# A change to a kernel

A Trainium2 kernel in raw Bass for eight cores. Each change is traced through the code before it is run; then its result is given, and at the end why.

## The inputs

From the reference program:

~~~python
D_MODEL = 1024
BATCH = 1
SEQ = 1024
DEPTH = 1
CHUNK = 64
NORM_EPS = 1e-6
NEG_INF = -1e30
SWA_HEADS = 8
SWA_KV_HEADS = 2
SWA_HEAD_DIM = 64
SWA_WINDOW = 128
SWA_WINDOW_CHUNKS = SWA_WINDOW // CHUNK
DIFF_HEADS = 4
DIFF_HEAD_DIM = 64
DIFF_Q_BLOCK = 128
A_Q = SWA_HEADS * SWA_HEAD_DIM
A_KV = SWA_KV_HEADS * SWA_HEAD_DIM
B_QK = DIFF_HEADS * 2 * DIFF_HEAD_DIM
B_V = DIFF_HEADS * 2 * DIFF_HEAD_DIM
N_BRANCHES = 2
GATE_W = N_BRANCHES * D_MODEL
SPLIT_WIDTHS = (A_Q, A_KV, A_KV, B_QK, B_QK, B_V, GATE_W)
IN_WIDTH = sum(SPLIT_WIDTHS)
PEER_HEADS = 8
PEER_N_KEYS = 128
PEER_EXPERTS = PEER_N_KEYS * PEER_N_KEYS
PEER_QUERY_DIM = 256
PEER_HALF = PEER_QUERY_DIM // 2
PEER_TOPK = 16
PEER_TOKEN_BLOCK = 128
kernel_name = "hybrid_swa_sink_diffattn_peer_block"
_drawn_inputs = setup_inputs
def setup_inputs(seed: int = 0) -> dict:
    key = jax.random.key(seed)
    ks = jax.random.split(key, 18)
    D = D_MODEL
    nrm = lambda k, shape, s: jax.random.normal(k, shape, jnp.float32) * s
    return {
        "x": nrm(ks[0], (BATCH, SEQ, D), 1.0),
        "norm_mix_g": 1.0 + nrm(ks[1], (DEPTH, D), 0.02),
        "w_in": nrm(ks[2], (DEPTH, D, IN_WIDTH), D ** -0.5),
        "gate_bias": nrm(ks[3], (DEPTH, GATE_W), 0.1),
        "sinks": nrm(ks[4], (DEPTH, SWA_HEADS), 0.5),
        "diff_lambda": nrm(ks[5], (DEPTH, 4, DIFF_HEAD_DIM), 0.1),
        "diff_subln_g": 1.0 + nrm(ks[6], (DEPTH, 2 * DIFF_HEAD_DIM), 0.02),
        "w_up_a": nrm(ks[7], (DEPTH, A_Q, D), A_Q ** -0.5),
        "w_up_b": nrm(ks[8], (DEPTH, B_V, D), B_V ** -0.5),
        "w_out": nrm(ks[9], (DEPTH, D, D), D ** -0.5),
        "norm_ffn_g": 1.0 + nrm(ks[10], (DEPTH, D), 0.02),
        "peer_wq": nrm(ks[11], (DEPTH, D, PEER_HEADS * PEER_QUERY_DIM), D ** -0.5),
        "peer_subkeys": nrm(ks[12], (DEPTH, PEER_HEADS, 2, PEER_N_KEYS, PEER_HALF), PEER_HALF ** -0.5),
        "peer_u": nrm(ks[13], (DEPTH, PEER_EXPERTS, D), D ** -0.5),
        "peer_v": nrm(ks[14], (DEPTH, PEER_EXPERTS, D), PEER_HEADS ** -0.5),
        "norm_final_g": 1.0 + nrm(ks[15], (D,), 0.02),
    }
def setup_inputs(seed=0):
    import zlib
    import numpy as np
    out = dict(_drawn_inputs(seed))
    spreads = {}
    factors = {'sinks': 6.239, 'diff_subln_g': 3.192, 'norm_final_g': 8.196, 'norm_ffn_g': 3.649}
    for name, (base, spread) in spreads.items():
        noise = np.random.default_rng([zlib.crc32(name.encode()), seed]).standard_normal(out[name].shape)
        drawn = base * np.exp(spread * noise) if base else spread * noise
        out[name] = __import__('jax').numpy.asarray(drawn.astype(out[name].dtype))
    for name, factor in factors.items():
        out[name] = (out[name] * factor).astype(out[name].dtype)
    return out
~~~

## The kernel

This version passes the check below. Parts that the changes do not touch are left out, as marked.

~~~python
import numpy as np
import concourse.bass as bass
from concourse import mybir
from concourse.alu_op_type import AluOpType as ALU
F32 = mybir.dt.float32
F32R = mybir.dt.float32r
U32 = mybir.dt.uint32
ACT = mybir.ActivationFunctionType
AX = mybir.AxisListType
CORES = 8
P = 128
D = 1024
T = 1024
KT = D // P
SLOTS = T // P
WC = 256
CHUNK, HD = 64, 64
EPS = 1e-6
LAMBDA_INIT = 0.2
SWA_HEADS, DIFF_HEADS = 8, 4
QA, KA, VA, QB, KB, VB, GL = 0, 512, 640, 768, 1280, 1792, 2304
PH, NK, TOPK = 8, 128, 16
EXPERTS = NK * NK
PICKS = PH * TOPK
SHORT = TOPK // 2
CANDS = TOPK + (TOPK - 1) * SHORT
LOWEST = -3.0e38
CHUNKS = ([("V", 0), ("Q", 0), ("Q", 1), ("Q", 2), ("Q", 3), ("SW", 0), ("V", 1), ("K", 0), ("K", 1)]
          + [("G", c) for c in range(8)] + [("U", c) for c in range(4)] + [("O", c) for c in range(4)]
          + [("W", h) for h in range(PH)])
NUMBER = {c: n for n, c in enumerate(CHUNKS)}
LATE = NUMBER["G", 0]
SPLIT = [n for n, (kind, _) in enumerate(CHUNKS) if kind not in "UW"]
SPLIT_KB = [64, 80, 96, 8]
RAW_KB = [128, 136, 144, 24, 32, 40, 48, 112, 120, 80]
EARLY_RAW = 3
LATE_RAW = [0, 1, 2, 3, 0, 1, 4, 5, 6, 2, 3, 0, 1, 4, 5, 6, 7, 8, 2, 3, 0, 1, 4, 9]
KEYS = [(0, 0), (0, 1), (1, 0), (1, 1), (2, 0), (3, 0), (2, 1), (3, 1)]
NEAR_USED = KEYS.index((3, 0)) + 1
def split_slot(n):
    if n < LATE:
        return n % 3 if n < NUMBER["K", 0] else 1 - (n - NUMBER["K", 0])
    return (1, 3, 0)[(SPLIT.index(n) - LATE) % 3]
def before_split(n):
    before = [m for m in SPLIT if m < n and split_slot(m) == split_slot(n)]
    return before[-1] if before else None
def raw_slot(n):
    if n < LATE:
        return n % EARLY_RAW
    return LATE_RAW[n - LATE]
def raw_loads(n):
    return 16 * sum(raw_slot(m) == raw_slot(n) for m in range(n + 1))
Q_BANKS = (4, 5, 0, 6)
RSTD_GROUPS = [slice(0, 2), slice(2, SLOTS)]
FOURS = PICKS // 4 - 3
_sizes = [4] * FOURS + [2, 2] + [1] * (PICKS - 4 * FOURS - 4)
GROUPS = [(sum(_sizes[:i]), sum(_sizes[:i + 1])) for i in range(len(_sizes))]
GROUP_OF = [i for i, (a, b) in enumerate(GROUPS) for _ in range(a, b)]
ROW_KB = [56, 112, 152, 160, 168, 64, 72, 88, 8, 16, 120, 24, 32, 40]
ROWS, NEW_ROWS = len(ROW_KB), 11
DIAGS = 4
FRONT = [("gain", 0), ("low", 0), ("split_first", 0), ("gain", 1), ("split_first", 1), ("low", 1), ("gain", 2)]
_between = {
    4: [("square", 0)],
    5: [("split", 1), ("split", 2), ("square", 1), ("rstd", 0), ("value_out", 0)]}
for _s in range(SLOTS):
    FRONT += [("value", 0, _s)]
    if _s + 3 < SLOTS:
        FRONT += [("gain", _s + 3)]
    if _s + 2 < SLOTS:
        FRONT += [("low", _s + 2)]
    FRONT += _between.get(_s, [])
_O = NUMBER["O", 0]
FRONT += [
# ... lines 75 to 105 left out
BACK = []
# ... lines 107 to 121 left out
def used_wait(eng, sems, n):
    kind, c = CHUNKS[n]
    sem, value = {"V": ("v_sum", 4 * c + 4), "Q": ("q_sum", c + 1), "SW": ("swa_kv_sum", 1), "K": ("k_sum", 4 * c + 4),
                  "G": ("gate_sum", c + 1), "U": ("up_sum", c + 1), "O": ("out_sum", c + 1),
                  "W": ("q2_sum", c + 1)}[kind]
    eng.wait_ge(sems[sem], value)
def f32(ap):
    return ap.bitcast(F32)
def rep(ap, axis, n):
    ap = ap.unsqueeze(axis)
    return ap.broadcast_to([n if a == axis else c for a, c in enumerate(ap.shape)])
def three_pass(nc, out, ah, al, bh, bl, first, last):
    nc.tensor.matmul(out, ah, bh, start=first, stop=False)
    nc.tensor.matmul(out, ah, bl, start=False, stop=False)
    return nc.tensor.matmul(out, al, bh, start=False, stop=last)
def build_program(nc):
    def dram(name, shape, kind="ExternalInput"):
        return nc.dram_tensor(name, shape, F32, kind=kind).ap()
# ... lines 140 to 144 left out
    experts = dram("experts", (EXPERTS, 2 * D))
# ... lines 146 to 154 left out
    out_d = dram("out", (P, D), "ExternalOutput")
    def at(name, kb, shape, dtype=F32):
        return nc.alloc_sbuf_tensor_at(name, shape, dtype, offset=16512 + int(kb * 1024))
    bank = nc.alloc_psum_tensor("banks", [P, 8, 512], F32)
# ... lines 159 to 187 left out
    bias = at("gate_bias_sb", 180, [P, 2 * D])
# ... lines 189 to 198 left out
    gain_final = at("gain_final", 203, [P, D])
    rows = [at(f"expert_rows{s}", kb, [P, 2 * D]) for s, kb in enumerate(ROW_KB)]
    y = at("y", 100, [P, D])
    q2T = [at(f"q2T{u}", 192 + u, [P, 2, P]) for u in range(2)]
# ... lines 203 to 208 left out
    expert, gate_w, hidden, act, act_w = (
        at(n, kb, [P, PICKS], U32 if n == "expert" else F32)
        for n, kb in (("expert", 199), ("gate_w", 199.5), ("hidden", 200), ("act", 200.5), ("act_w", 201)))
    top = at("top", 201.5, [P, 2, TOPK])
    top_i = at("top_index", 201.625, [P, 2, TOPK], U32)
    top_f = at("top_index_f", 201.75, [P, 2, TOPK])
    best = at("best", 201.875, [P, TOPK])
    best_i = at("best_index", 201.9375, [P, TOPK], U32)
    place = at("place", 202, [P, TOPK])
    rank_i = at("rank_i", 202.0625, [P, TOPK], U32)
    rank = at("rank", 202.125, [P, 2, TOPK])
    begin = at("row_begin", 202.25, [P, TOPK])
    found = at("found", 202.3125, [P, 2, TOPK])
    best_e = at("best_exp", 202.4375, [P, TOPK])
    best_n = at("best_norm", 202.5, [P, 2])
    expert_f = at("expert_f", 202.5625, [P, TOPK])
    last_f = at("last_rows_f", 202.625, [P, 2])
    last_uv = at("last_rows", 202.65625, [P, 2], U32)
    ss, sd, rs = (at(n, 207.5 + kb, [P, 16]) for n, kb in (("sumsq_sb", 0), ("std_sb", 0.0625), ("rstd_sb", 0.125)))
    eps = at("eps", 207.6875, [P, 1])
    iota = at("iota16_sb", 207.75, [P, TOPK])
    lam = at("lambda_small", 207.8125, [P, 8])
    g_sub = at("subln_gain", 198, [P, P])
    mx, ng, sm, rc, es, sink = (at(n, 198.5 + m / 32, [P, SWA_HEADS]) for m, n in
                                enumerate(("max", "negmax", "sum", "recip", "sink_term", "sink")))
    mx_d, ng_d, sm_d, rc_d = (at(n, 198.6875 + m / 32, [P, DIFF_HEADS, 2]) for m, n in
                              enumerate(("max_d", "negmax_d", "sum_d", "recip_d")))
    ratio = at("ratio", 198.8125, [P, DIFF_HEADS])
    lam_in = at("lambda_parts", 196, [P, 4, HD])
    lam_prod = at("lambda_products", 197, [P, 2, HD])
    rs_diag = at("rstd_diag", 203, [P, SLOTS, P])
    ones = at("ones", 175, [P, P])
    g_mix = at("mix_gain", 207.71875, [P, KT])
    S = {}
    def sem(*names):
        for n in names:
            S[n] = nc.alloc_semaphore(n)
    x_in = [nc.alloc_semaphore(f"x_in{s}") for s in range(SLOTS)]
    w_in = [nc.alloc_semaphore(f"w_in{s}") for s in range(len(RAW_KB))]
    xT_in = [nc.alloc_semaphore(f"x_turned_in{s}") for s in range(SLOTS)]
    row_in = [nc.alloc_semaphore(f"row_in{s}") for s in range(ROWS)]
    sem("ident_in", "gain_in", "first_in", "small_in", "swa_tab_in", "gate_bias_in", "subkeys_in", "x_own_in", "gain_ffn_in", "diff_tab_in",
        "gain_final_in", "last_v_in", "stored", "eps_set",
        "sumsq", "std", "rs_diag_made", "rstd_k_out", "x_hi", "first_hi", "w_hi", "v_out", "q_out", "qT_out", "swa_kv_out", "kT_swa_out", "lam_exp", "swa_exped",
        "swa_t_out",
        "k_hi", "q_hi", "exped", "t_out", "head_std", "sig_done", "oT_out", "mT_hi", "x1_squared", "std2", "x_ps", "x2T_out",
        "q2T_out", "keys_out",
        "best_exped", "gelued", "diag_made", "std3",
        "dve", "rstd", "ones_set", "k_scaled", "k_out", "q_lo", "x_gained", "x_lo", "first_lo", "w_lo", "lam_sum", "swa_masked", "o_swa", "masked", "weighed", "o_out",
        "head_squared", "o_ready", "gate_added", "merged", "mT_lo", "x1_added", "x1_summed", "x1_gained", "rstd2", "best_in", "picked",
        "dotted", "act_weighed", "acc_summed", "normed",
        "spread", "v_sum", "q_sum", "q_turned", "swa_kv_sum", "k_turned", "swa_scored", "swa_turned", "swa_valued", "k_sum", "scored",
        "turned", "valued", "gate_sum", "o_turned", "up_sum", "m_turned", "out_sum", "x2_turned", "q2_sum",
        "key_scored", "half_added", "added")
    x_ps = bank[:, 0:2, :].rearrange("p b c -> p (b c)")
    with nc.Block() as block:
        @block.sync
        def _(eng):
            def load(n):
                before = [m for m in range(n) if raw_slot(m) == raw_slot(n)]
                if before and before[-1] in SPLIT:
                    eng.wait_ge(S["w_lo"], SPLIT.index(before[-1]) + 1)
                elif before:
                    used_wait(eng, S, before[-1])
                eng.dma_start(raw[raw_slot(n)][:, :, :], weights[n]).then_inc(w_in[raw_slot(n)], 16)
            def load_x(s):
                eng.dma_start(x_raw[s][:, :], x_rows[s]).then_inc(x_in[s], 16)
            def load_xT(s):
                eng.dma_start(xg[s][:, :, :], x_turned[s]).then_inc(xT_in[s], 16)
            load_xT(0)
            eng.dma_start(g_mix[:, :], mix_gain).then_inc(S["gain_in"], 16)
            half = KT // 2
            eng.dma_start(raw[0][:, :half, :], weights[0][:, :half, :]).then_inc(S["first_in"], 16)
            load_xT(1)
            eng.dma_start(raw[0][:, half:, :], weights[0][:, half:, :]).then_inc(w_in[0], 16)
            for s in range(2, SLOTS):
                load_xT(s)
            load(1)
# ... lines 287 to 294 left out
            eng.dma_start(g_sub[:, :], subln_g.partition_broadcast(P)).then_inc(S["small_in"], 16)
            eng.wait_ge(S["x_lo"], SLOTS)
            load_x(2)
            load(4)
# ... lines 299 to 302 left out
            for s in range(5, SLOTS):
                if s == SLOTS - 1:
                    eng.wait_ge(S["sumsq"], 1)
                load_x(s)
            eng.dma_start(swa_tab[:, :, :], swa_bias).then_inc(S["swa_tab_in"], 16)
            eng.dma_start(diff_tab[:, :], diff_bias[0]).then_inc(S["diff_tab_in"], 16)
            load(7)
            eng.wait_ge(S["swa_masked"], 1)
            eng.dma_start(bias[:, :], gate_bias.partition_broadcast(P)).then_inc(S["gate_bias_in"], 16)
            for n in range(8, LATE + EARLY_RAW):
                load(n)
            eng.wait_ge(S["spread"], 1)
            eng.dma_start(gain_final[:, :], gains["norm_final_g"].partition_broadcast(P)).then_inc(S["gain_final_in"], 16)
            def load_table(h):
                eng.wait_ge(S["masked"], h)
                eng.dma_start(diff_tab[:, :], diff_bias[h]).then_inc(S["diff_tab_in"], 16)
# ... lines 319 to 332 left out
            eng.dma_start(x_own[:, :], x_rows[0]).then_inc(S["x_own_in"], 16)
            for n in range(NUMBER["U", 2], NUMBER["O", 3]):
                load(n)
            eng.wait_ge(S["valued"], DIFF_HEADS)
            for n in (NUMBER["W", 0], NUMBER["W", 1], NUMBER["O", 3], NUMBER["W", 2], NUMBER["W", 3]):
                load(n)
            used_wait(eng, S, NUMBER["G", 7])
            eng.dma_start(skT[:, :, :], subkeys).then_inc(S["subkeys_in"], 16)
            for n in range(NUMBER["W", 4], NUMBER["W", PH - 1]):
                load(n)
            used_wait(eng, S, NUMBER["O", 1])
            load(NUMBER["W", PH - 1])
            for b in range(2):
                half = slice(b * 512, (b + 1) * 512)
                eng.wait_ge(S["normed"], b + 1)
                eng.dma_start(out_d[:, half], y[:, half]).then_inc(S["stored"], 16)
            eng.wait_ge(S["stored"], 32)
        @block.gpsimd
        def _(eng):
            for j in range(PICKS):
                if j < 2:
                    eng.wait_ge(S["picked"], j + 1)
                elif j == SHORT or j % TOPK == 0:
                    eng.wait_ge(S["picked"], j // TOPK + 3)
                if ROW_KB[j % ROWS] == RAW_KB[raw_slot(NUMBER["W", 1])] and j < ROWS:
                    used_wait(eng, S, NUMBER["W", 1])
                if j == NEW_ROWS:
                    used_wait(eng, S, len(CHUNKS) - 1)
                if j >= ROWS:
                    eng.wait_ge(S["added"], j - ROWS + 1)
                if j == PICKS - 1:
                    eng.wait_ge(S["picked"], PH + 3)
                if j < PICKS - 1:
                    eng.indirect_dma_start(rows[j % ROWS][:, :], None, experts,
                                           bass.IndirectOffsetOnAxis(expert[:, j:j + 1], 0)).then_inc(row_in[j % ROWS], 16)
                else:
                    for i, came in enumerate((row_in[j % ROWS], S["last_v_in"])):
                        eng.indirect_dma_start(rows[j % ROWS][:, i * D:(i + 1) * D], None,
                                               experts.rearrange("e (i d) -> (e i) d", i=2),
                                               bass.IndirectOffsetOnAxis(last_uv[:, i:i + 1], 0)).then_inc(came, 16)
        @block.tensor
        def _(eng):
            def two(t, s, k):
                return t[:, s, 0, k, :], t[:, s, 1, k, :]
            def turn(pairs):
                for dst, src in pairs:
                    last = nc.tensor.transpose(dst, src, ident)
                return last
            def project(chunk, to, left, k0=0, k1=KT, start=True, stop=True):
                n = NUMBER[chunk]
                eng.wait_ge(w_in[raw_slot(n)], raw_loads(n))
                for k in range(k0, k1):
                    last = nc.tensor.matmul(to, left[:, k, :], raw[raw_slot(n)][:, k, :], start=start and k == k0,
                                            stop=stop and k == k1 - 1)
                return last
            def out(c, k0, k1):
                n = NUMBER["O", c]
                u = split_slot(n)
                eng.wait_ge(S["w_lo"], SPLIT.index(n) + 1)
                eng.wait_ge(S["mT_lo"], k1 // 2)
                for k in range(k0, k1):
                    last = three_pass(nc, bank[:, c % 2, 0:WC], mT[:, 0, k, :], mT[:, 1, k, :], wh[u][:, k, :],
                                      wl[u][:, k, :], k == 0, k == KT - 1)
                return last
            def query2(h, i, to, k0, k1):
                n = NUMBER["W", h]
                eng.wait_ge(w_in[raw_slot(n)], raw_loads(n))
                for k in range(k0, k1):
                    last = nc.tensor.matmul(to, raw[raw_slot(n)][:, k, i * P:(i + 1) * P], x2T[:, k, :], start=k == 0,
                                            stop=k == KT - 1)
                return last
            for step, *a in FRONT + BACK:
# ... lines 405 to 617 left out
                    else:
                        eng.wait_ge(S["subkeys_in"], 16)
                    for i in range(2):
                        last = nc.tensor.matmul(bank[:, 7, i * P:(i + 1) * P], q2T[h % 2][:, i, :],
                                                skT[:, 2 * h + i, :], start=True, stop=True)
                    last.then_inc(S["key_scored"], 1)
                elif step == "dots_x":
                    for b in range(2):
                        nc.tensor.matmul(bank[:, 2 + b, :], ident, x1[:, b * 512:(b + 1) * 512], start=True, stop=False)
                elif step == "add":
                    j = a[0]
                    eng.wait_ge(S["diag_made"], j + 1)
                    if j == PICKS - 1:
                        eng.wait_ge(S["last_v_in"], 16)
                    for b in range(2):
                        last = nc.tensor.matmul(bank[:, 2 + b, :], diag[j % DIAGS][:, :],
                                                rows[j % ROWS][:, D + b * 512:D + (b + 1) * 512],
                                                start=False, stop=j == PICKS - 1)
                        if j == PICKS - 1 and b == 0:
                            last.then_inc(S["half_added"], 1)
                    last.then_inc(S["added"], 1)
        @block.scalar
        def _(eng):
            def copy(dst, src, name, scale=1.0):
                nc.scalar.activation(dst, src, ACT.Copy, scale=scale).then_inc(S[name], 1)
            eng.wait_ge(S["eps_set"], 1)
            nc.scalar.activation(sd[:, 15:16], eps[:, :], ACT.Sqrt)
            for step, *a in FRONT + BACK:
                if step == "gain":
                    s = a[0]
                    eng.wait_ge(S["x_gained"], s + 1)
                    copy(xT[:, s, 0, :, :], xg[s][:, :, :], "x_hi")
                elif step == "split_first" and a[0] == 0:
                    eng.wait_ge(S["first_in"], 16)
                    copy(wh[0][:, :KT // 2, :], raw[0][:, :KT // 2, :], "first_hi")
                    eng.wait_ge(w_in[0], 16)
                    copy(wh[0][:, KT // 2:, :], raw[0][:, KT // 2:, :], "w_hi")
                elif step == "square":
                    s = a[0]
                    eng.wait_ge(x_in[s], 16)
                    if s:
                        eng.wait_ge(S["sumsq"], s)
                    nc.scalar.activation(squares[:, :], x_raw[s][:, :], ACT.Square,
                                         accum_out=ss[:, s:s + 1]).then_inc(S["sumsq"], 1)
                elif step == "rstd":
                    group = RSTD_GROUPS[a[0]]
                    eng.wait_ge(S["sumsq"], group.stop)
                    nc.scalar.activation(sd[:, group], ss[:, group], ACT.Sqrt, bias=eps[:, :],
                                         scale=1.0 / D).then_inc(S["std"], 1)
                elif step in ("split", "split_high"):
                    n = a[0]
# ... lines 669 to 673 left out
                    elif n == 2:
                        eng.wait_ge(S["x_lo"], SLOTS)
                    copy(wh[split_slot(n)][:, :, :], raw[raw_slot(n)][:, :, :], "w_hi")
                elif step == "value_out":
# ... lines 678 to 735 left out
                elif step == "key_out":
                    h, half = a
                    t = slice(half * 512, (half + 1) * 512)
                    eng.wait_ge(S["k_scaled"], KEYS.index((h, half)) + 1)
                    copy(kh[h % 2][:, t], ks[h % 2][:, t], "k_hi")
                elif step == "turn_w":
# ... lines 742 to 748 left out
                elif step == "head_norm":
                    eng.wait_ge(S["head_squared"], DIFF_HEADS)
                    nc.scalar.activation(sd[:, 8:12], ss[:, 8:12], ACT.Sqrt, bias=eps[:, :],
                                         scale=1.0 / (2 * HD)).then_inc(S["head_std"], 1)
                elif step == "turn_o":
                    b = a[0]
# ... lines 755 to 765 left out
                elif step == "residual":
# ... lines 767 to 769 left out
                    nc.scalar.activation(squares2[:, w], x1[:, w], ACT.Square,
                                         accum_out=ss[:, 12 + c:13 + c]).then_inc(S["x1_squared"], 1)
                elif step == "norm2" and a[0] == 0:
                    eng.wait_ge(S["x1_summed"], 1)
                    nc.scalar.activation(sd[:, 12:13], ss[:, 8:9], ACT.Sqrt, bias=eps[:, :],
                                         scale=1.0 / D).then_inc(S["std2"], 1)
                elif step == "turn_x2":
                    c = a[0]
# ... lines 778 to 792 left out
                elif step == "shares":
                    h = a[0]
                    eng.wait_ge(S["best_in"], h + 1)
                    eng.wait_ge(S["rstd2"], 1)
                    nc.scalar.activation(best_e[:, :], best_e[:, :], ACT.Exp, scale=rs[:, 12:13],
                                         accum_out=best_n[:, 0:1]).then_inc(S["best_exped"], 1)
                elif step == "gelu":
                    g = slice(*GROUPS[a[0]])
                    eng.wait_ge(S["dotted"], GROUPS[a[0]][1])
                    nc.scalar.activation(act[:, g], hidden[:, g], ACT.Gelu, scale=rs[:, 12:13]).then_inc(S["gelued"], 1)
                elif step == "add":
                    j = a[0]
                    eng.wait_ge(S["act_weighed"], GROUP_OF[j] + 1)
                    if j >= DIAGS:
                        eng.wait_ge(S["added"], j - DIAGS + 1)
                    nc.scalar.activation(diag[j % DIAGS][:, :], ident, ACT.Copy,
                                         scale=act_w[:, j:j + 1]).then_inc(S["diag_made"], 1)
            nc.scalar.activation(sd[:, 14:15], eps[:, :], ACT.Sqrt)
            for b in range(2):
                if b:
                    eng.wait_ge(S["added"], PICKS)
                else:
                    eng.wait_ge(S["half_added"], 1)
                nc.scalar.activation(squares2[:, b * 512:(b + 1) * 512], bank[:, 2 + b, :], ACT.Square,
                                     accum_out=ss[:, 9 + b:10 + b]).then_inc(S["sumsq"], 1)
            eng.wait_ge(S["acc_summed"], 1)
            nc.scalar.activation(sd[:, 13:14], ss[:, 11:12], ACT.Sqrt, bias=eps[:, :], scale=1.0 / D).then_inc(S["std3"], 1)
        @block.vector
        def _(eng):
            links = [0]
            def link(ins):
                links[0] += 1
                ins.then_inc(S["dve"], 1)
                eng.wait_ge(S["dve"], links[0])
            def minus(dst, src, hi, name):
                nc.vector.tensor_tensor(dst, src, f32(hi), ALU.subtract).then_inc(S[name], 1)
            def first_picks():
                link(nc.vector.tensor_copy(top_f[:, :, 0:SHORT], top_i[:, :, 0:SHORT]))
                link(nc.vector.scalar_tensor_tensor(out=expert_f[:, 0:1], in0=top_f[:, 0, 0:1], scalar=float(NK),
                                                    in1=top_f[:, 1, 0:1], op0=ALU.mult, op1=ALU.add))
                nc.vector.tensor_copy(expert[:, 0:1], expert_f[:, 0:1]).then_inc(S["picked"], 1)
                sums = cand[:, 0:SHORT * SHORT]
                link(nc.vector.tensor_tensor(sums.rearrange("p (a b) -> p a b", b=SHORT), rep(top[:, 0, 0:SHORT], 2, SHORT),
                                             rep(top[:, 1, 0:SHORT], 1, SHORT), ALU.add))
                link(nc.vector.max(best[:, 0:SHORT], sums))
                link(nc.vector.max_index(best_i[:, 0:SHORT], best[:, 0:SHORT], sums))
# ... lines 839 to 848 left out
                link(nc.vector.scalar_tensor_tensor(out=expert_f[:, 0:SHORT], in0=found[:, 0, 0:SHORT], scalar=float(NK),
                                                    in1=found[:, 0, SHORT:TOPK], op0=ALU.mult, op1=ALU.add))
                nc.vector.tensor_copy(expert[:, 1:SHORT], expert_f[:, 1:SHORT]).then_inc(S["picked"], 1)
            def top16(n, values, left_of, out, out_i, midway=None):
                for r in range(n):
                    last = nc.vector.max(out(r)[:, 0:8], values(r))
# ... lines 855 to 868 left out
                link(last)
            nc.vector.memset(eps[:, :], EPS).then_inc(S["eps_set"], 1)
            for step, *a in FRONT + BACK:
                if step == "gain":
# ... lines 873 to 876 left out
                    nc.vector.tensor_tensor(xg[s][:, :, :], xg[s][:, :, :], rep(g_mix[:, :], 2, P),
                                            ALU.mult).then_inc(S["x_gained"], 1)
                elif step == "low":
                    s = a[0]
# ... lines 881 to 888 left out
                elif step == "rstd":
                    group = RSTD_GROUPS[a[0]]
                    eng.wait_ge(S["std"], a[0] + 1)
                    nc.vector.reciprocal(rs[:, group], sd[:, group]).then_inc(S["rstd"], 1)
                elif step in ("split", "split_low"):
                    n, u = a[0], split_slot(a[0])
                    eng.wait_ge(S["w_hi"], SPLIT.index(n) + 1)
                    minus(wl[u][:, :, :], raw[raw_slot(n)][:, :, :], wh[u][:, :, :], "w_lo")
                elif step == "key_out":
# ... lines 898 to 904 left out
                    nc.vector.tensor_tensor(ks[h % 2][:, t], bank[:, 4 + i % 2, :], rstd_k[:, t],
                                            ALU.mult).then_inc(S["k_scaled"], 1)
                elif step == "key_low":
                    h, half = a
                    t = slice(half * 512, (half + 1) * 512)
                    eng.wait_ge(S["k_hi"], KEYS.index((h, half)) + 1)
                    minus(kl[h % 2][:, t], ks[h % 2][:, t], kh[h % 2][:, t], "k_out")
                elif step == "query_split":
                    eng.wait_ge(S["q_hi"], 1)
                    minus(ql[:, :, :], qT[:, 4:8, :], qh[:, :, :], "q_lo")
                elif step == "lambda" and a[0] == 0:
                    eng.wait_ge(S["small_in"], 64)
                    for m in range(2):
                        nc.vector.tensor_tensor_reduce(
                            out=lam_prod[:, m, :], in0=lam_in[:, 2 * m, :], in1=lam_in[:, 2 * m + 1, :], scale=1.0,
                            scalar=0.0, op0=ALU.mult, op1=ALU.add, accum_out=lam[:, m:m + 1]).then_inc(S["lam_sum"], 1)
                    link(nc.vector.tensor_scalar(g_sub[:, :], g_sub[:, :], 1.0 - LAMBDA_INIT, None, ALU.mult))
                elif step == "lambda":
# ... lines 923 to 927 left out
                elif step == "swa_scores":
# ... lines 929 to 936 left out
                    nc.vector.tensor_tensor(es[:, :], sink[:, :], mx[:, :], ALU.subtract)
                    nc.vector.tensor_scalar(ng[:, :], mx[:, :], -1.0, None, ALU.mult).then_inc(S["swa_masked"], 1)
                elif step == "swa_softmax":
                    eng.wait_ge(S["swa_exped"], 1)
                    link(nc.vector.tensor_tensor(sm[:, :], sm[:, :], es[:, :], ALU.add))
                    link(nc.vector.reciprocal(rc[:, :], sm[:, :]))
                elif step == "swa_values":
                    eng.wait_ge(S["swa_valued"], 1)
                    nc.vector.tensor_tensor(o[:, 0:512].rearrange("p (h e) -> p h e", e=HD),
                                            bank[:, 7, :].rearrange("p (h e) -> p h e", e=HD),
                                            rep(rc[:, :], 2, HD), ALU.mult).then_inc(S["o_swa"], 1)
                elif step == "scores":
                    h = a[0]
# ... lines 950 to 960 left out
                    link(last)
                    nc.vector.tensor_scalar(ng_d[:, h, :], mx_d[:, h, :], -1.0, None, ALU.mult).then_inc(S["masked"], 1)
                elif step == "softmax":
                    h = a[0]
# ... lines 965 to 970 left out
                    nc.vector.scalar_tensor_tensor(out=s2[:, 0, :], in0=s2[:, 1, :], scalar=ratio[:, h:h + 1],
                                                   in1=s2[:, 0, :], op0=ALU.mult, op1=ALU.add).then_inc(S["weighed"], 1)
                elif step == "attend":
                    h = a[0]
                    oh = o[:, (4 + h) * P:(5 + h) * P]
                    eng.wait_ge(S["valued"], h + 1)
                    nc.vector.tensor_scalar(oh, bank[:, 7, h * P:(h + 1) * P], rc_d[:, h, 0:1], None,
                                            ALU.mult).then_inc(S["o_out"], 1)
                    eng.wait_ge(S["o_out"], h + 1)
                    nc.vector.tensor_tensor_reduce(out=bank[:, 7, h * P:(h + 1) * P], in0=oh, in1=oh, scale=1.0, scalar=0.0,
                                                   op0=ALU.mult, op1=ALU.add,
                                                   accum_out=ss[:, 8 + h:9 + h]).then_inc(S["head_squared"], 1)
                elif step == "gate_out":
                    c = a[0]
# ... lines 985 to 987 left out
                    nc.vector.scalar_tensor_tensor(
                        out=sig[:, c // 4, (c % 4) * WC:(c % 4 + 1) * WC], in0=bank[:, 4 + c % 2, 0:WC],
                        scalar=rs[:, 0:1], in1=bias[:, c * WC:(c + 1) * WC], op0=ALU.mult,
                        op1=ALU.add).then_inc(S["gate_added"], 1)
                elif step == "head_norm":
                    eng.wait_ge(S["head_std"], 1)
# ... lines 994 to 999 left out
                elif step == "merge":
# ... lines 1001 to 1004 left out
                    link(nc.vector.tensor_tensor(sig[:, :, w], sig[:, :, w],
                                                 bank[:, 2 + c, :].rearrange("p (b n) -> p b n", b=2), ALU.mult))
                    nc.vector.tensor_tensor(merged[:, w], sig[:, 0, w], sig[:, 1, w], ALU.add).then_inc(S["merged"], 1)
                elif step == "low_m":
                    c = a[0]
# ... lines 1010 to 1013 left out
                elif step == "residual":
# ... lines 1015 to 1017 left out
                    if c == 0:
                        eng.wait_ge(S["x_own_in"], 16)
                        eng.wait_ge(S["gain_ffn_in"], 16)
                    nc.vector.tensor_tensor(x1[:, w], bank[:, c % 2, 0:WC], x_own[:, w], ALU.add).then_inc(S["x1_added"], 1)
                    eng.wait_ge(S["x1_added"], c + 1)
                    nc.vector.tensor_tensor(x1g[:, w], x1[:, w], gain_ffn[:, w], ALU.mult).then_inc(S["x1_gained"], 1)
                elif step == "norm2" and a[0] == 0:
                    eng.wait_ge(S["x1_squared"], 4)
                    nc.vector.tensor_reduce(ss[:, 8:9], ss[:, 12:16], axis=AX.X, op=ALU.add).then_inc(S["x1_summed"], 1)
                elif step == "norm2":
                    eng.wait_ge(S["std2"], 1)
                    nc.vector.reciprocal(rs[:, 12:13], sd[:, 12:13]).then_inc(S["rstd2"], 1)
                elif step == "keys":
                    h = a[0]
# ... lines 1032 to 1034 left out
                elif step == "sums":
# ... lines 1036 to 1040 left out
                    top16(1, lambda r: cand[:, :], lambda r: cand_left[:, :], lambda r: best[:, :], lambda r: best_i[:, :])
                    nc.vector.tensor_scalar(best_e[:, :], best[:, :], best[:, 0:1], None,
                                            ALU.subtract).then_inc(S["best_in"], 1)
                elif step == "picks":
                    h = a[0]
                    nc.vector.tensor_copy(place[:, :], best_i[:, :])
                    link(nc.vector.tensor_scalar(rank_i[:, :], best_i[:, :], float(SHORT), 0.0, ALU.subtract, ALU.max))
                    link(nc.vector.tensor_single_scalar(rank_i[:, :], rank_i[:, :], 3, ALU.logical_shift_right))
                    link(nc.vector.tensor_copy(rank[:, 0, :], rank_i[:, :]))
                    link(nc.vector.scalar_tensor_tensor(out=begin[:, :], in0=rank[:, 0, :], scalar=1.0, in1=rank[:, 0, :],
                                                        op0=ALU.min, op1=ALU.add))
                    link(nc.vector.scalar_tensor_tensor(out=rank[:, 1, :], in0=begin[:, :], scalar=-float(SHORT),
                                                        in1=place[:, :], op0=ALU.mult, op1=ALU.add))
                    ranked = hot[:, :, :, :].rearrange("p q k r -> p (q k) r")
                    link(nc.vector.tensor_tensor(ranked, rep(rank[:, :, :].rearrange("p q k -> p (q k)"), 2, TOPK),
                                                 rep(iota[:, :], 1, 2 * TOPK), ALU.is_equal))
                    link(nc.vector.tensor_tensor(hot[:, :, :, :], hot[:, :, :, :], rep(top_f[:, :, :], 2, TOPK), ALU.mult))
                    link(nc.vector.tensor_reduce(found[:, :, :].rearrange("p q k -> p (q k)"), ranked, axis=AX.X,
                                                 op=ALU.add))
                    link(nc.vector.scalar_tensor_tensor(out=expert_f[:, :], in0=found[:, 0, :], scalar=float(NK),
                                                        in1=found[:, 1, :], op0=ALU.mult, op1=ALU.add))
                    first = 0 if h else SHORT
                    nc.vector.tensor_copy(expert[:, h * TOPK + first:(h + 1) * TOPK],
                                          expert_f[:, first:]).then_inc(S["picked"], 1)
                    if h == PH - 1:
                        for i in range(2):
                            last = nc.vector.tensor_scalar(last_f[:, i:i + 1], expert_f[:, TOPK - 1:], 2.0, float(i),
                                                           ALU.mult, ALU.add)
                        link(last)
                        nc.vector.tensor_copy(last_uv[:, :], last_f[:, :]).then_inc(S["picked"], 1)
                elif step == "shares":
                    h = a[0]
                    eng.wait_ge(S["best_exped"], h + 1)
                    link(nc.vector.reciprocal(best_n[:, 1:2], best_n[:, 0:1]))
                    link(nc.vector.tensor_scalar(gate_w[:, h * TOPK:(h + 1) * TOPK], best_e[:, :], best_n[:, 1:2], None,
                                                 ALU.mult))
                elif step == "dot":
                    j = a[0]
                    u = rows[j % ROWS][:, 0:D]
                    if j == 0:
                        eng.wait_ge(S["x_ps"], 1)
                    eng.wait_ge(row_in[j % ROWS], 16 * (j // ROWS) + 16)
                    nc.vector.tensor_tensor_reduce(out=u, in0=u, in1=x_ps, scale=1.0, scalar=0.0, op0=ALU.mult,
                                                   op1=ALU.add, accum_out=hidden[:, j:j + 1]).then_inc(S["dotted"], 1)
                elif step == "weigh":
                    g = slice(*GROUPS[a[0]])
                    eng.wait_ge(S["gelued"], a[0] + 1)
                    nc.vector.tensor_tensor(act_w[:, g], act[:, g], gate_w[:, g], ALU.mult).then_inc(S["act_weighed"], 1)
            eng.wait_ge(S["sumsq"], SLOTS + 2)
            nc.vector.tensor_tensor(ss[:, 11:12], ss[:, 9:10], ss[:, 10:11], ALU.add).then_inc(S["acc_summed"], 1)
            eng.wait_ge(S["std3"], 1)
            link(nc.vector.reciprocal(rs[:, 13:14], sd[:, 13:14]))
            eng.wait_ge(S["gain_final_in"], 16)
            for b in range(2):
                half = slice(b * 512, (b + 1) * 512)
                nc.vector.scalar_tensor_tensor(out=y[:, half], in0=bank[:, 2 + b, :], scalar=rs[:, 13:14],
                                               in1=gain_final[:, half], op0=ALU.mult, op1=ALU.mult).then_inc(S["normed"], 1)
def bias_tables(core):
    q = np.arange(P)[:, None]
    k = np.concatenate([np.arange(P), np.arange(P) - P])[None, :]
    behind = q // CHUNK - k // CHUNK
    seen = ((behind == 0) | (behind == 1)) & (k + core * P >= 0)
    swa = np.stack([np.where(seen, -8 * 2.0 ** -(h + 1) * np.abs(q - k), -8e30) for h in range(SWA_HEADS)], 1)
    k = (np.arange(P)[None, :] - P * np.arange(SLOTS)[:, None]).reshape(1, T)
    seen = (k // CHUNK <= q // CHUNK) & (k + core * P >= 0)
    diff = np.stack([np.where(seen, -8 * 2.0 ** (-2 * (h + 1)) * np.abs(q - k), -8e30) for h in range(DIFF_HEADS)], 0)
    return swa.astype(np.float32), diff.astype(np.float32)
def weight_chunks(w_in, w_up_a, w_up_b, w_out, peer_wq):
    swa_q = [QA + h * HD + d for j in range(4) for h in (j, 4 + j) for d in range(HD)]
# ... lines 1110 to 1142 left out
    for core in range(CORES):
# ... lines 1144 to 1152 left out
~~~

## The check

Each version is built for the chip and then run in the instruction-level simulator with its race detector on. The run must end, and the outputs must be finite and agree with the reference within bounds. A version can fail by a data race, a semaphore race, a deadlock, NaN or inf, wrong values, a read of memory that it has not written, or a refusal by the build. The simulator fills memory that was never written with NaN and refuses most reads of bytes that still belong to an earlier tile.

## Change 1, to the kernel above

~~~diff
--- before.py
+++ after.py
@@ -59,6 +59,7 @@
 ROW_KB = [56, 112, 152, 160, 168, 64, 72, 88, 8, 16, 120, 24, 32, 40]
 ROWS, NEW_ROWS = len(ROW_KB), 11
 DIAGS = 4
+LAST = 3
 FRONT = [("gain", 0), ("low", 0), ("split_first", 0), ("gain", 1), ("split_first", 1), ("low", 1), ("gain", 2)]
 _between = {
     4: [("square", 0)],
@@ -222,8 +223,8 @@
     best_e = at("best_exp", 202.4375, [P, TOPK])
     best_n = at("best_norm", 202.5, [P, 2])
     expert_f = at("expert_f", 202.5625, [P, TOPK])
-    last_f = at("last_rows_f", 202.625, [P, 2])
-    last_uv = at("last_rows", 202.65625, [P, 2], U32)
+    last_f = at("last_rows_f", 202.625, [P, 2, LAST])
+    last_uv = at("last_rows", 202.65625, [P, 2, LAST], U32)
     ss, sd, rs = (at(n, 207.5 + kb, [P, 16]) for n, kb in (("sumsq_sb", 0), ("std_sb", 0.0625), ("rstd_sb", 0.125)))
     eps = at("eps", 207.6875, [P, 1])
     iota = at("iota16_sb", 207.75, [P, TOPK])
@@ -247,16 +248,17 @@
     w_in = [nc.alloc_semaphore(f"w_in{s}") for s in range(len(RAW_KB))]
     xT_in = [nc.alloc_semaphore(f"x_turned_in{s}") for s in range(SLOTS)]
     row_in = [nc.alloc_semaphore(f"row_in{s}") for s in range(ROWS)]
+    last_v_in = [nc.alloc_semaphore(f"last_v_in{i}") for i in range(LAST)]
     sem("ident_in", "gain_in", "first_in", "small_in", "swa_tab_in", "gate_bias_in", "subkeys_in", "x_own_in", "gain_ffn_in", "diff_tab_in",
-        "gain_final_in", "last_v_in", "stored", "eps_set",
+        "gain_final_in", "stored", "eps_set",
         "sumsq", "std", "rs_diag_made", "rstd_k_out", "x_hi", "first_hi", "w_hi", "v_out", "q_out", "qT_out", "swa_kv_out", "kT_swa_out", "lam_exp", "swa_exped",
         "swa_t_out",
         "k_hi", "q_hi", "exped", "t_out", "head_std", "sig_done", "oT_out", "mT_hi", "x1_squared", "std2", "x_ps", "x2T_out",
         "q2T_out", "keys_out",
-        "best_exped", "gelued", "diag_made", "std3",
+        "best_exped", "gelued", "diag_made", "std3", "normed_first",
         "dve", "rstd", "ones_set", "k_scaled", "k_out", "q_lo", "x_gained", "x_lo", "first_lo", "w_lo", "lam_sum", "swa_masked", "o_swa", "masked", "weighed", "o_out",
         "head_squared", "o_ready", "gate_added", "merged", "mT_lo", "x1_added", "x1_summed", "x1_gained", "rstd2", "best_in", "picked",
-        "dotted", "act_weighed", "acc_summed", "normed",
+        "dotted", "act_weighed", "half_sum", "gained", "rstd3", "normed",
         "spread", "v_sum", "q_sum", "q_turned", "swa_kv_sum", "k_turned", "swa_scored", "swa_turned", "swa_valued", "k_sum", "scored",
         "turned", "valued", "gate_sum", "o_turned", "up_sum", "m_turned", "out_sum", "x2_turned", "q2_sum",
         "key_scored", "half_added", "added")
@@ -342,13 +344,12 @@
                 load(n)
             used_wait(eng, S, NUMBER["O", 1])
             load(NUMBER["W", PH - 1])
-            for b in range(2):
-                half = slice(b * 512, (b + 1) * 512)
-                eng.wait_ge(S["normed"], b + 1)
-                eng.dma_start(out_d[:, half], y[:, half]).then_inc(S["stored"], 16)
+            eng.wait_ge(S["normed"], 1)
+            eng.dma_start(out_d[:, 512:], y[:, 512:]).then_inc(S["stored"], 16)
             eng.wait_ge(S["stored"], 32)
         @block.gpsimd
         def _(eng):
+            half_rows = experts.rearrange("e (i d) -> (e i) d", i=2)
             for j in range(PICKS):
                 if j < 2:
                     eng.wait_ge(S["picked"], j + 1)
@@ -360,16 +361,19 @@
                     used_wait(eng, S, len(CHUNKS) - 1)
                 if j >= ROWS:
                     eng.wait_ge(S["added"], j - ROWS + 1)
-                if j == PICKS - 1:
+                if j == PICKS - LAST:
                     eng.wait_ge(S["picked"], PH + 3)
-                if j < PICKS - 1:
+                if j < PICKS - LAST:
                     eng.indirect_dma_start(rows[j % ROWS][:, :], None, experts,
                                            bass.IndirectOffsetOnAxis(expert[:, j:j + 1], 0)).then_inc(row_in[j % ROWS], 16)
                 else:
-                    for i, came in enumerate((row_in[j % ROWS], S["last_v_in"])):
-                        eng.indirect_dma_start(rows[j % ROWS][:, i * D:(i + 1) * D], None,
-                                               experts.rearrange("e (i d) -> (e i) d", i=2),
-                                               bass.IndirectOffsetOnAxis(last_uv[:, i:i + 1], 0)).then_inc(came, 16)
+                    r = j - PICKS + LAST
+                    eng.indirect_dma_start(rows[j % ROWS][:, 0:D], None, half_rows,
+                                           bass.IndirectOffsetOnAxis(last_uv[:, 0, r:r + 1], 0)).then_inc(row_in[j % ROWS], 16)
+            for r in range(LAST):
+                j = PICKS - LAST + r
+                eng.indirect_dma_start(rows[j % ROWS][:, D:2 * D], None, half_rows,
+                                       bass.IndirectOffsetOnAxis(last_uv[:, 1, r:r + 1], 0)).then_inc(last_v_in[r], 16)
         @block.tensor
         def _(eng):
             def two(t, s, k):
@@ -627,8 +631,8 @@
                 elif step == "add":
                     j = a[0]
                     eng.wait_ge(S["diag_made"], j + 1)
-                    if j == PICKS - 1:
-                        eng.wait_ge(S["last_v_in"], 16)
+                    if j >= PICKS - LAST:
+                        eng.wait_ge(last_v_in[j - PICKS + LAST], 16)
                     for b in range(2):
                         last = nc.tensor.matmul(bank[:, 2 + b, :], diag[j % DIAGS][:, :],
                                                 rows[j % ROWS][:, D + b * 512:D + (b + 1) * 512],
@@ -815,8 +819,14 @@
                     eng.wait_ge(S["half_added"], 1)
                 nc.scalar.activation(squares2[:, b * 512:(b + 1) * 512], bank[:, 2 + b, :], ACT.Square,
                                      accum_out=ss[:, 9 + b:10 + b]).then_inc(S["sumsq"], 1)
-            eng.wait_ge(S["acc_summed"], 1)
-            nc.scalar.activation(sd[:, 13:14], ss[:, 11:12], ACT.Sqrt, bias=eps[:, :], scale=1.0 / D).then_inc(S["std3"], 1)
+            eng.wait_ge(S["sumsq"], SLOTS + 2)
+            eng.wait_ge(S["half_sum"], 1)
+            nc.scalar.activation(sd[:, 13:14], ss[:, 10:11], ACT.Sqrt, bias=ss[:, 11:12], scale=1.0 / D).then_inc(S["std3"], 1)
+            eng.wait_ge(S["rstd3"], 1)
+            eng.wait_ge(S["gained"], 1)
+            copy(y[:, 0:512], y[:, 0:512], "normed_first", rs[:, 13:14])
+            eng.wait_ge(S["normed_first"], 1)
+            eng.dma_start(out_d[:, 0:512], y[:, 0:512]).then_inc(S["stored"], 16)
         @block.vector
         def _(eng):
             links = [0]
@@ -1064,10 +1074,10 @@
                                           expert_f[:, first:]).then_inc(S["picked"], 1)
                     if h == PH - 1:
                         for i in range(2):
-                            last = nc.vector.tensor_scalar(last_f[:, i:i + 1], expert_f[:, TOPK - 1:], 2.0, float(i),
+                            last = nc.vector.tensor_scalar(last_f[:, i, :], expert_f[:, TOPK - LAST:], 2.0, float(i),
                                                            ALU.mult, ALU.add)
                         link(last)
-                        nc.vector.tensor_copy(last_uv[:, :], last_f[:, :]).then_inc(S["picked"], 1)
+                        nc.vector.tensor_copy(last_uv[:, :, :], last_f[:, :, :]).then_inc(S["picked"], 1)
                 elif step == "shares":
                     h = a[0]
                     eng.wait_ge(S["best_exped"], h + 1)
@@ -1086,15 +1096,15 @@
                     g = slice(*GROUPS[a[0]])
                     eng.wait_ge(S["gelued"], a[0] + 1)
                     nc.vector.tensor_tensor(act_w[:, g], act[:, g], gate_w[:, g], ALU.mult).then_inc(S["act_weighed"], 1)
-            eng.wait_ge(S["sumsq"], SLOTS + 2)
-            nc.vector.tensor_tensor(ss[:, 11:12], ss[:, 9:10], ss[:, 10:11], ALU.add).then_inc(S["acc_summed"], 1)
+            eng.wait_ge(S["gain_final_in"], 16)
+            eng.wait_ge(S["sumsq"], SLOTS + 1)
+            nc.vector.tensor_scalar(ss[:, 11:12], ss[:, 9:10], 1.0 / D, EPS, ALU.mult, ALU.add).then_inc(S["half_sum"], 1)
+            nc.vector.tensor_tensor(y[:, 0:512], bank[:, 2, :], gain_final[:, 0:512], ALU.mult).then_inc(S["gained"], 1)
             eng.wait_ge(S["std3"], 1)
-            link(nc.vector.reciprocal(rs[:, 13:14], sd[:, 13:14]))
-            eng.wait_ge(S["gain_final_in"], 16)
-            for b in range(2):
-                half = slice(b * 512, (b + 1) * 512)
-                nc.vector.scalar_tensor_tensor(out=y[:, half], in0=bank[:, 2 + b, :], scalar=rs[:, 13:14],
-                                               in1=gain_final[:, half], op0=ALU.mult, op1=ALU.mult).then_inc(S["normed"], 1)
+            nc.vector.reciprocal(rs[:, 13:14], sd[:, 13:14]).then_inc(S["rstd3"], 1)
+            eng.wait_ge(S["rstd3"], 1)
+            nc.vector.scalar_tensor_tensor(out=y[:, 512:], in0=bank[:, 3, :], scalar=rs[:, 13:14], in1=gain_final[:, 512:],
+                                           op0=ALU.mult, op1=ALU.mult).then_inc(S["normed"], 1)
 def bias_tables(core):
     q = np.arange(P)[:, None]
     k = np.concatenate([np.arange(P), np.arange(P) - P])[None, :]
~~~

### Trace

1. The diff, in order.
- `LAST = 3` is added.
- `last_f` and `last_uv` grow from [P,2] to [P,2,3].
- `last_v_in` becomes a list of three semaphores. `acc_summed` goes. `normed_first`, `half_sum`, `gained` and `rstd3` arrive.
- SP stores only `y[:, 512:]`, after `normed` 1, and still waits for `stored` 32.
- Pool: picks 125 to 127 load the u half in the loop, and their v halves follow in a second loop.
- PE: adds 125 to 127 wait for their own `last_v_in`.
- ACT: the final Sqrt takes `ss[:, 10:11]` with bias `ss[:, 11:12]`. ACT then scales `y[:, 0:512]` in place and issues its store.
- DVE, `picks`: three indices per half are made.
- DVE, tail: half sum, an early bank 2 times gain, reciprocal, then bank 3 only.

2. Sizes. `last_f` takes 6 × 4 = 24 bytes at 202.625 KB, and `last_uv` starts 0.03125 KB = 32 bytes later, so there is no overlap. `last_uv` takes 24 bytes from 202.65625 KB and ends near 202.68 KB; `gain_final` starts at 203 KB. Among the printed buffers nothing lies between. Some allocations are left out.

3. Index values. For h = 7, `expert_f[:, TOPK - LAST:]` is columns 13 to 15, and 7·16 + 13 = 125, so the columns are picks 125, 126 and 127. The value is 2e + i, which fits the rows of `"e (i d) -> (e i) d"`. The largest is 32767, exact in fp32. Both sides of the `tensor_scalar` are [P,3]. Two of these run and `link(last)` waits on the second only; the DVE queue is strict FIFO, and the two writes are to different columns. Does the wait cover the first one's write? The Trainium skill says an instruction does not start until the pipe of the one before has emptied, unless it is not held, so the page leaves a small opening. On the strict FIFO queue the second instruction's semaphore, for which `link` waits, is raised only after the first instruction has completed. That closes it.

4. `picked` values. `first_picks` is partly left out; its printed lines increment twice. Eight `picks` steps bring 10, and the last copy 11 = PH + 3. Pool waits: j = 0 for 1, j = 1 for 2, j = 8 for 3, j = 16 for 4, j = 112 for 10, j = 125 for 11. Picks 126 and 127 come later on the same queue. `last_uv` is therefore written before all six reads.

5. Row slots. 125 % 14 = 13, 126 % 14 = 0, 127 % 14 = 1. Before its u load, j = 125 waits for `added` 112, which covers pick 111 in slot 13. j = 126 waits for 113 (pick 112, slot 0) and j = 127 for 114 (pick 113, slot 1). The v loads come after all of these on Pool, so each slot's old v half has been read. The old u half was overwritten by its `dot`, and `added` of that pick implies `diag_made`, `act_weighed`, `gelued` and `dotted`. Ordered.

6. Row semaphores. Only the u load increments `row_in[j % ROWS]` for these picks, once by 16. `dot` 125 waits for 16·8 + 16 = 144 on slot 13: picks 13, 27, ..., 125 are nine loads, 144. Slot 0 for pick 126: 16·9 + 16 = 160, ten loads. Slot 1 for 127 likewise is 160. `dot` writes `[:, 0:D]` while the v load fills `[:, D:2D]`; these are disjoint bytes.

7. Could the late v loads deadlock? Add 125 needs v 0, issued after u 127, which needs only `added` 114. Adds up to 124 never wait on `last_v_in`. The `picked` 11 wait moved two picks earlier, but its increment directly follows the tenth on DVE, with only a `link` between. j = 112 already needed the tenth. No cycle appears. The order in BACK is left out.

8. PE reads `rows[...]` v bytes in adds 125 to 127 after `last_v_in[0..2]` reach 16. Each semaphore has one DMA, so no partial count from another transfer can satisfy a wait.

9. Tail, first half. PE increments `half_added` after pick 127's bank 2 matmul. ACT squares bank 2, making `sumsq` 8 + 1 = 9. DVE waits for 9, then reads `ss[:, 9:10]`, writes `ss[:, 11:12]` and reads bank 2. At that time PE may write bank 3, or ACT may read bank 3. Is there a bank conflict? DVE holds bank 2 and ACT has finished with it; the others are in bank 3. None. ACT's accumulator goes to column 10, DVE uses 9 and 11.

10. The removed wait was `sumsq` 10 on DVE. DVE's next bank 3 read comes after `std3`. ACT's Sqrt waits for `sumsq` `SLOTS + 2` = 10, whose last increment follows `added` 128. So the bank 3 read is ordered behind PE's final matmul and ACT's square.

11. `y[:, 0:512]`, 100 to 102 KB, is now written before the b = 1 square ends and before `added` 128. Which accesses can still be running? PE reads slot 1's v bytes at 116 to 120 KB and `diag[3]`; ACT writes `squares2[:, 512:]`. No row slot touches 100 to 102 KB (88 ends at 96, 112 starts above). The addresses of `diag` and `squares2` are left out. If `squares2` began at `y`'s address, its first half would be finished at `sumsq` 9 and its second would lie at 102 to 104. No printed line shows an overlap.

12. Arithmetic: ss10/D + (ss9/D + EPS) under the root equals the old expression. The bias is a [P,1] fp32 SBUF pointer, as `eps` is. `half_sum` 1 orders its write. `rs[:, 13:14]` is written, then `rstd3` gates both the DVE scalar read and ACT. ACT also waits for `gained` 1 before reading `y`. A Copy with a per-partition scale already occurs for `diag`. In-place element for element on ACT, then `normed_first` 1 gates the store.

13. `gain_final_in` is awaited before the first gain read, now earlier in the tail. Its load waits only for `spread`. Fine.

14. Stores: ACT's DMA adds 16, SP's adds 16. `stored` reaches 32 only when both have landed fully; no smaller wait exists. The halves of `out_d` are disjoint and cover 1024 columns. SP's wait for `normed` 1 matches the single increment, and no `acc_summed` or old `last_v_in` use remains in the printed lines.

15. Semaphore count: 40 in the old lists, three more, and roughly 110 named, under the 256 on the core, of which some are reserved.

16. Weighing: no printed line fails. The riskiest new access is DVE reading bank 2 and writing `y[:, 0:512]` while bank 3 is still in use; `eng.wait_ge(S["sumsq"], SLOTS + 1)` closes its PSUM part. What remains is the hidden addresses of `diag` and `squares2`. The forecast is a pass.

Verdict before the run: it passes the check (chance of passing: 89 in 100).

### Result

The version passed the check. It also gave the right result on a Trainium2 chip.

## Why change 1 passed

A near version failed with a data race:

~~~text
PsumBankConflict: PSUM bank conflict (core 0): Activation READ(banks) and the earlier DVE READ(banks) both use PSUM bank 2, partitions 0-31, and nothing orders them: the earlier instruction is DVE instruction #736 and engine Activation is only synchronized with DVE instructions through #735.
Prior Instruction I-4737 : DVE TensorTensor wait:S[half_added]>=1 out=[dt.float32@y_138_set:[[1024, 128], [1, 512]]] in=[dt.float32@banks_set+1024:[[4096, 128], [1, 512]], dt.float32@gain_final_123_set:[[1024, 128], [1, 512]]] op=AluOpType.mult  update:S[gained]++1
[cut]
~~~

From that version to this one:

~~~diff
--- before.py
+++ after.py
@@ -1097,19 +1097,13 @@
                     eng.wait_ge(S["gelued"], a[0] + 1)
                     nc.vector.tensor_tensor(act_w[:, g], act[:, g], gate_w[:, g], ALU.mult).then_inc(S["act_weighed"], 1)
-            def gained(b):
-                half = slice(b * 512, (b + 1) * 512)
-                nc.vector.tensor_tensor(y[:, half], bank[:, 2 + b, :], gain_final[:, half], ALU.mult).then_inc(S["gained"], 1)
             eng.wait_ge(S["gain_final_in"], 16)
-            eng.wait_ge(S["half_added"], 1)
-            gained(0)
             eng.wait_ge(S["sumsq"], SLOTS + 1)
             nc.vector.tensor_scalar(ss[:, 11:12], ss[:, 9:10], 1.0 / D, EPS, ALU.mult, ALU.add).then_inc(S["half_sum"], 1)
-            eng.wait_ge(S["added"], PICKS)
-            gained(1)
+            nc.vector.tensor_tensor(y[:, 0:512], bank[:, 2, :], gain_final[:, 0:512], ALU.mult).then_inc(S["gained"], 1)
             eng.wait_ge(S["std3"], 1)
             nc.vector.reciprocal(rs[:, 13:14], sd[:, 13:14]).then_inc(S["rstd3"], 1)
             eng.wait_ge(S["rstd3"], 1)
-            eng.wait_ge(S["gained"], 2)
-            nc.vector.tensor_scalar(y[:, 512:], y[:, 512:], rs[:, 13:14], None, ALU.mult).then_inc(S["normed"], 1)
+            nc.vector.scalar_tensor_tensor(out=y[:, 512:], in0=bank[:, 3, :], scalar=rs[:, 13:14], in1=gain_final[:, 512:],
+                                           op0=ALU.mult, op1=ALU.mult).then_inc(S["normed"], 1)
 def bias_tables(core):
     q = np.arange(P)[:, None]
~~~

The place most easily broken is the tail, where ACT and DVE both read bank 2. ACT squares `bank[:, 2 + b, :]` for b = 0 after `half_added` 1. DVE multiplies `bank[:, 2, :]` by the gain only after `eng.wait_ge(S["sumsq"], SLOTS + 1)`, that is 9: eight earlier squares plus this one. The square has then completed.

The near version placed `gained(0)` right behind `eng.wait_ge(S["half_added"], 1)`, the same event that releases ACT. The message names that pair: DVE TensorTensor I-4737, waiting `S[half_added]>=1`, and an Activation READ of bank 2, partitions 0-31, with nothing between. The deciding rule is in both the message and the Trainium skill's PSUM page: two engines on one bank × quadrant must be ordered, even when both only read.

`gained(1)` after `added` 128 had likely the same fault against ACT's square of bank 3, but the message does not name it. This version reads bank 3 on DVE behind `std3`. ACT's Sqrt follows `sumsq` 10, so both squares are finished by then. The skill page says such reads collide on hardware with status 1004; no chip run of the near version is shown.

The trace in hindsight. The forecast was right. Steps 9 and 10 decided it: `sumsq` 9 protects bank 2, and `sumsq` 10 through `std3` protects bank 3. One side statement is false and one estimate is high. Step 13, "Its load waits only for `spread`": the same SP queue first waits for others, such as `swa_masked` 1 and `sumsq` 1, all before the tail. Step 15, "roughly 110 named": the new list has 103, so 146 with the 43 in lists, still under the 256 on the core, of which some are reserved. Step 4 rests on the partly hidden `first_picks`, step 7 on the hidden order of BACK, step 11 on the hidden addresses of `diag` and `squares2`. The pass in simulator and on the chip leaves no fault seen from these.

To carry over. When a tail moves a PSUM read earlier, check that it waits for the other engine's read of that bank to finish, and not only for the matmul that releases both readers.
